# A change to a kernel

A Trainium2 kernel in raw Bass. Each change is traced through the code before it is run; then its result is given, and at the end why.

## The inputs

From the reference program:

~~~python
D_MODEL = 1024
BATCH = 1
SEQ = 512
DEPTH = 1
GRID_W = 64
D_CONV = 512
CONV_K = 31
NA_HEADS = 8
NA_HEAD_DIM = 64
D_NA = NA_HEADS * NA_HEAD_DIM
D_IN = 2 * D_CONV + 3 * D_NA
D_MIX = D_CONV + D_NA
WIN_H = 8
WIN_W = 16
QB = WIN_W
KBW = 2 * WIN_W
N_COL_BLOCKS = GRID_W // QB
N_EXPERTS = 32
TOP_K = 4
D_FF = D_MODEL
SWIGLU_LIMIT = 7.0
SWIGLU_ALPHA = 1.702
MOE_BLOCK = 128
EPS = 1e-5
kernel_name = "hybrid_conformer_conv_natten2d_moe_encoder"
_drawn_inputs = setup_inputs
def setup_inputs(seed: int = 0) -> dict:
    key = jax.random.key(seed)
    ks = jax.random.split(key, 22)
    def nrm(k, shape, scale):
        return jax.random.normal(k, shape, jnp.float32) * scale
    return {
        "x": nrm(ks[0], (BATCH, SEQ, D_MODEL), 1.0),
        "g_mix": 1.0 + nrm(ks[1], (DEPTH, D_MODEL), 0.02),
        "w_in": nrm(ks[2], (DEPTH, D_MODEL, D_IN), D_MODEL ** -0.5),
        "b_in": nrm(ks[3], (DEPTH, D_IN), 0.01),
        "conv_w": nrm(ks[4], (DEPTH, CONV_K, D_CONV), CONV_K ** -0.5),
        "conv_b": nrm(ks[5], (DEPTH, D_CONV), 0.01),
        "ln_g": 1.0 + nrm(ks[6], (DEPTH, D_CONV), 0.02),
        "ln_b": nrm(ks[7], (DEPTH, D_CONV), 0.01),
        "rpb": nrm(ks[8], (DEPTH, NA_HEADS, 2 * WIN_H - 1, 2 * WIN_W - 1), 0.02),
        "w_out": nrm(ks[9], (DEPTH, D_MIX, D_MODEL), D_MIX ** -0.5),
        "b_out": nrm(ks[10], (DEPTH, D_MODEL), 0.01),
        "g_ffn": 1.0 + nrm(ks[11], (DEPTH, D_MODEL), 0.02),
        "w_router": nrm(ks[12], (DEPTH, D_MODEL, N_EXPERTS), D_MODEL ** -0.5),
        "b_router": nrm(ks[13], (DEPTH, N_EXPERTS), 0.01),
        "w_gate": nrm(ks[14], (DEPTH, N_EXPERTS, D_MODEL, D_FF), D_MODEL ** -0.5),
        "b_gate": nrm(ks[15], (DEPTH, N_EXPERTS, D_FF), 0.01),
        "w_up": nrm(ks[16], (DEPTH, N_EXPERTS, D_MODEL, D_FF), D_MODEL ** -0.5),
        "b_up": nrm(ks[17], (DEPTH, N_EXPERTS, D_FF), 0.01),
        "w_down": nrm(ks[18], (DEPTH, N_EXPERTS, D_FF, D_MODEL), D_FF ** -0.5),
        "b_down": nrm(ks[19], (DEPTH, N_EXPERTS, D_MODEL), 0.01),
        "g_final": 1.0 + nrm(ks[20], (D_MODEL,), 0.02),
    }
def setup_inputs(seed=0):
    import zlib
    import numpy as np
    out = dict(_drawn_inputs(seed))
    spreads = {}
    factors = {'ln_b': 4.794,
     'rpb': 4.608,
     'b_gate': 8.0,
     'b_up': 8.0,
     'b_down': 8.0,
     'g_final': 8.702,
     'b_in': 2.667}
    for name, (base, spread) in spreads.items():
        noise = np.random.default_rng([zlib.crc32(name.encode()), seed]).standard_normal(out[name].shape)
        drawn = base * np.exp(spread * noise) if base else spread * noise
        out[name] = __import__('jax').numpy.asarray(drawn.astype(out[name].dtype))
    for name, factor in factors.items():
        out[name] = (out[name] * factor).astype(out[name].dtype)
    return out
~~~

## The kernel

This version passes the check below. Parts that the changes do not touch are left out, as marked.

~~~python
import numpy as np
import concourse.bass as bass
from concourse import mybir
from contextlib import ExitStack
F32 = mybir.dt.float32
F32R = mybir.dt.float32r
BF16 = mybir.dt.bfloat16
I32 = mybir.dt.int32
U32 = mybir.dt.uint32
ALU = mybir.AluOpType
ACT = mybir.ActivationFunctionType
AX = mybir.AxisListType
P = 128
SEQ, D_MODEL = 512, 1024
# ... lines 15 to 21 left out
N_EXPERTS, TOP_K, D_FF = 32, 4, 1024
# ... lines 23 to 25 left out
KD = D_MODEL // P
# ... lines 27 to 32 left out
SMALL = CAP // 2
# ... lines 34 to 38 left out
NJ = NQ * TOP_K
UNITS = 7
PIECES, PIECE = 12, 2048
KPP = PIECE // D_MODEL
# ... lines 43 to 48 stand in the diff
def encoder_kernel(nc, x, g_mix, w_in, b_in, conv_w, conv_b, ln_g, ln_b, rpb, w_out, b_out,
                   g_ffn, w_router, b_router, w_gate, b_gate, w_up, b_up, w_down, b_down,
                   g_final, out):
    ctx = ExitStack()
    with ctx:
        def sem(name):
            return ctx.enter_context(nc.semaphore(name))
# ... lines 56 to 59 left out
        def area(name, shape, dt=F32):
            at = free[0]
# ... lines 62 to 66 left out
        def over(name, at, word, shape, dt=F32R):
# ... lines 68 to 79 left out
        w_raw = [over(f"w_raw{i}", *piece_at[i], [P, PIECE], F32) for i in range(PIECES)]
        w_low = [over(f"w_low{i}", *piece_at[i], [P, PIECE]) for i in range(PIECES)]
        bias_gu = over("bias_gu", v_at, 1024, [P, D_MODEL])
        bias_d = over("bias_d", a_at, 1024, [P, D_MODEL])
        xT_high = over("xT_high", k_at, 0, [P, 2, 4 * CAP])
        xT_low = over("xT_low", k_at, 1024, [P, 2, 4 * CAP])
        x0T_high = over("x0T_high", m_at, 1024, [P, 2, 4 * CAP])
        x0T_low = over("x0T_low", m_at, 2048, [P, 2, 4 * CAP])
        hT_high = over("hT_high", m_at, 2048, [P, 2, 4 * CAP])
        hT_low = over("hT_low", m_at, 3072, [P, 2, 4 * CAP])
        xS = over("xS", k_at, 0, [P, KD, 2, SMALL])
        hS = over("hS", m_at, 2048, [P, KD, 2, SMALL])
        fold_g = over("fold_g", t_at, 0, [SMALL, D_MODEL])
        fold_u = over("fold_u", q_at, 0, [SMALL, D_MODEL])
        fold_d = over("fold_d", m_at, 1024, [SMALL, D_MODEL])
# ... lines 95 to 105 left out
        before = area_m[:, 1792:1920]
# ... lines 107 to 123 left out
        def split_parts(g):
            if g >= 16:
                ks = slice(2 * (g - 16), 2 * (g - 16) + 2)
                return unit(5)[:, ks, :], v_high[:, ks, :], win_low[4][:, ks, :]
            place, c = groups[g]
            cols = slice(c * P, (c + 1) * P)
            high = glu_high[:, g % 4] if g < 8 else q0_high[:, :, :] if g == 8 else (q_high, k_high)[place - 3][:, c]
# ... lines 131 to 188 left out
        first_slot, pos_i, slot = (over(name, t_at, 2048 + NJ * i, [P, NJ], I32)
# ... lines 190 to 193 left out
        earlier = area_t[:, 2128 + 4 * NJ:2128 + 4 * NJ + 64].rearrange("p (n a b) -> p n a b", n=NQ, a=TOP_K)
# ... lines 195 to 198 left out
        key_col, n_below, not_first, is_small, place_2, place = (area_k[:, 96 + i:97 + i] for i in range(6))
# ... lines 200 to 209 left out
        sel_gate = over("sel_gate", mean_at, 0, [P, CAP])
        sel_up = over("sel_up", v_at, 0, [P, CAP])
        half_gate = over("half_gate", v_at, 640, [P, CAP])
        half_up = over("half_up", v_at, 768, [P, CAP])
# ... lines 214 to 221 left out
        small = sb("small", [P, 24])
# ... lines 223 to 237 left out
        pair = [ctx.enter_context(nc.psum_tensor(f"pair{i}", [P, 1024], F32)) for i in range(4)]
        bank = [pair[i // 2][:, 512 * (i % 2):512 * (i % 2 + 1)] for i in range(8)]
# ... lines 240 to 242 left out
        raw_piece = [sem(f"raw_piece{i}") for i in range(PIECES)]
# ... lines 244 to 322 left out
        xg_transposed = sem("xg_transposed")
        high_ready = sem("high_ready")
        low_ready = sem("low_ready")
        piece_used = sem("piece_used")
        sel_in_ready = sem("sel_in_ready")
        gate_rows_ready = sem("gate_rows_ready")
        gate_rows_turned = sem("gate_rows_turned")
        gate_cols_ready = sem("gate_cols_ready")
        late_gates_ready = sem("late_gates_ready")
        late_rows_known = sem("late_rows_known")
# ... lines 333 to 346 left out
        xT_high_ready = sem("xT_high_ready")
        xT_low_ready = sem("xT_low_ready")
        silu_done = sem("silu_done")
        u_limited = sem("u_limited")
# ... lines 351 to 353 left out
        hT_low_ready = sem("hT_low_ready")
        y_ready = sem("y_ready")
        y_stored = sem("y_stored")
# ... lines 357 to 373 left out
        def piece_src(i, e):
            return w_rows[i // 4][e, :, (i % 4) * PIECE:(i % 4 + 1) * PIECE]
# ... lines 376 to 382 left out
        OUT_BANKS = ((0, 1), (2, 3), (4, 6), (5, 7))
# ... lines 384 to 387 left out
        MEAN_AT, CENTRE_AT, SQUARE_AT, BOUT_AT, TURN_AT = 16, 19, 20, 23, 23
# ... lines 389 to 392 left out
        def turned_at(i, behind):
            at = [10, TURN_AT, 26, 34]
# ... lines 395 to 397 left out
        def _(sp):
            for n in range(NQ):
                sp.dma_start(h[:, n, :], x_blocks[n]).then_inc(x_loaded[n], 16)
            sp.dma_start(stage[0:20, 0, :], b_in[0].rearrange("(c p) -> c p", p=P)).then_inc(stage_loaded, 16)
            sp.dma_start(stage[0:CONV_K * CC, 1, :],
                         conv_w[0].rearrange("k (c p) -> (k c) p", p=P)).then_inc(stage_loaded, 16)
            for n in range(NQ):
                sp.wait_ge(x_loaded[n], 16)
            for i, col in enumerate((1, 0, 2, 3, 4)):
                sp.dma_start(unit(1 + i), win_v[:, :, col * HALF:(col + 1) * HALF]).then_inc(win_loaded[i], 16)
            spare = y_rows[LATE * CAP:, :].rearrange("(p i) (j f) -> p (i j) f", p=CAP, f=HALF)
            sp.wait_ge(zeros_ready, 1)
            sp.dma_start(spare, zeros[0:CAP].unsqueeze(1).to_broadcast([CAP, spare.shape[1], spare.shape[2]])).then_inc(y_stored, 16)
            sp.wait_ge(rpb_tile_loaded, 16)
            for c in range(QB):
                sp.dma_start(rpb_pad[c], rpb_tile[:, :]).then_inc(rpb_stored, 16)
            sp.wait_ge(rpb_stored, 16 * QB)
            copy_size = (HEADS * RPB_H + 1) * RPB_PITCH
            for pair in range(HEADS // 2):
                if pair:
                    sp.wait_ge(tables_ready, 8 * pair)
                for r in range(N_ROWS):
# ... lines 420 to 422 left out
                    sp.dma_start(raw_bias[r::N_ROWS, :, :], src).then_inc(raw_loaded, 16)
                if pair == 0:
                    halves = y_rows[0:LATE * CAP, :].rearrange("(m s i) (j f) -> (i j) m s f", s=4, i=SMALL, f=HALF)[:, :, 2, :]
                    sp.dma_start(halves, zeros.unsqueeze(1).to_broadcast([P, LATE // 2, HALF])).then_inc(halves_zeroed, 16)
            def load(i, e):
                sp.dma_start(w_raw[i][:, :], piece_src(i, e)).then_inc(raw_piece[i], 16)
            sp.wait_ge(proj_done, 12)
            sp.dma_start(unit(1), wout_v[:, :, HALF:]).then_inc(wout_loaded[1], 16)
            sp.wait_ge(proj_done, 20)
            sp.dma_start(unit(6), wout_v[:, :, 0:HALF]).then_inc(wout_loaded[0], 16)
            sp.dma_start(bout_raw, bass.AP(b_out.tensor, b_out.offset, [[0, 64], [1, D_MODEL]])).then_inc(bout_loaded, 16)
            for i in range(3):
                load(i, 0)
            sp.wait_ge(wout_done, 2 * NQ)
            for i in range(3, 5):
                load(i, 0)
# ... lines 439 to 445 stand in the diff
                load(i, e)
# ... lines 447 to 467 stand in the diff
            trips = sp.value_load(n_ovf[0:1, 0:1], min_val=0, max_val=MAX_OVERFLOW)
            with sp.If(trips > 0):
                sp.wait_ge(late_added, NQ)
                with sp.Fori(0, trips) as t:
                    e = sp.value_load(ovf_exp[0:1, bass.ds(t, 1)], min_val=0, max_val=N_EXPERTS - 1)
                    for i in range(PIECES):
                        reload(i, e, EXTRA_BASE - PIECES + PIECES * t + i)
            for n in range(NQ):
                sp.wait_ge(final_ready, n + 1)
                sp.dma_start(out_blocks[n], out_tile[n]).then_inc(out_stored, 16)
            sp.wait_ge(out_stored, 16 * NQ)
        @block.gpsimd
        def _(pool):
# ... lines 481 to 484 left out
            g.memset(before, 1.0).then_inc(consts_ready, 1)
# ... lines 486 to 497 left out
            g.tensor_copy(before_b[:, :], before).then_inc(consts_ready, 1)
# ... lines 499 to 535 left out
            def expert_at(b):
                return pool.value_load(order[0:1, bass.ds(b, 1)], min_val=0, max_val=N_EXPERTS - 1)
# ... lines 538 to 599 left out
        def _(act):
# ... lines 601 to 619 left out
            def win_high_part(g):
                loaded, high, _ = split_parts(g)
# ... lines 622 to 664 left out
            def wout_high_part(p):
                half, c = WOUT_PARTS[p]
                act.wait_ge(wout_loaded[half], 16)
                ks = slice(2 * c, 2 * c + 2)
# ... lines 669 to 717 left out
            def high_part(i, b, at):
                act.wait_ge(raw_piece[i], 16 * (b + 1))
                if not (isinstance(at, int) and at < HIGH_RING):
                    act.wait_ge(piece_used, at - AHEAD)
                s.copy(w_high[:, i % HIGH_RING, :], w_raw[i][:, :]).then_inc(high_ready, 1)
# ... lines 723 to 756 left out
            def high_last(c, at):
                act.wait_ge(raw_piece[UP + c], 16 * (N_EXPERTS + 1))
                act.wait_ge(piece_used, at - AHEAD)
                s.copy(w_high[:, (DOWN + c) % HIGH_RING, :], w_raw[UP + c][:, :]).then_inc(high_ready, 1)
# ... lines 761 to 775 left out
            s.copy(bias_d[:, :], bias_stage).then_inc(bias_high, 1)
            def rows_out(b, at, unstored=0):
                act.wait_ge(y_stored, 16 * (b + 1 - unstored))
                act.wait_ge(piece_used, at)
                s.copy(y_sb[0:CAP, :], pair[2][0:CAP, :]).then_inc(y_ready, 1)
                act.wait_ge(y_ready, b + 1 - unstored)
                act.dma_start(y_rows[bass.ds(b * CAP, CAP), :], y_sb[0:CAP, :]).then_inc(y_stored, 16)
            def rows_out_small(b, count):
                act.wait_ge(folded, count)
                s.copy(y_sb[SMALL:CAP, :], pair[2][SMALL:CAP, :]).then_inc(y_ready, 1)
                act.wait_ge(y_ready, b + 1)
                act.dma_start(y_rows[bass.ds(b * CAP + SMALL, SMALL), :], y_sb[SMALL:CAP, :]).then_inc(y_stored, 16)
            def fold_copy(to, of, at):
                act.wait_ge(piece_used, at)
                s.copy(to[:, :], of[0:SMALL, :]).then_inc(fold_copied, 1)
            def late_high_part(i, at, of):
                act.wait_ge(piece_used, at)
                s.activation(late_high[i][:, :], of[:, :], ACT.Identity, scale=row_gate[:, i:i + 1]).then_inc(late_high_ready, 1)
            def silu(b, at):
                act.wait_ge(piece_used, at)
                if not (isinstance(b, int) and b == 0):
                    act.wait_ge(h_tok_ready, b)
                s.activation(g_silu, pair[0][0:CAP, :], ACT.Silu, scale=SWIGLU_ALPHA).then_inc(silu_done, 1)
            def silu_small(b, count):
                act.wait_ge(folded, count)
                s.activation(g_silu[SMALL:, :], pair[0][SMALL:CAP, :], ACT.Silu, scale=SWIGLU_ALPHA).then_inc(silu_done, 1)
            def turned():
                return pair[3][:, :].rearrange("p (b t) -> p b t", b=2)[:, :, 0:4 * CAP]
            def turned_small():
                return pair[3][:, :].rearrange("p (k t) -> p k t", k=KD)[:, :, SMALL:CAP]
# ... lines 806 to 833 stand in the diff
                    if i == 2:
# ... lines 835 to 850 stand in the diff
                    if i + AHEAD < DOWN:
                        high_part(i + AHEAD, j + 1, base + i + AHEAD)
                    elif i + AHEAD < PIECES:
                        high_part(i + AHEAD, j, base + i + AHEAD)
                    else:
# ... lines 856 to 867 stand in the diff
                high_part(at % DOWN, at // DOWN, at)
                if i == UP:
                    silu(0, UP)
                    xS_part(1)
            act_even(0, 0)
            with act.Fori(0, N_EXPERTS // 2 - 2) as jj:
# ... lines 874 to 880 stand in the diff
            act.wait_ge(hT_low_ready, N_EXPERTS)
            late_high_part(1, EXTRA_BASE, pair[0])
            act.wait_ge(overflow_ready, 2)
            trips = act.value_load(n_ovf[0:1, 0:1], min_val=0, max_val=MAX_OVERFLOW)
            with act.If(trips > 0):
                act.wait_ge(late_added, NQ)
                xT_high_part(N_EXPERTS)
                with act.Fori(0, trips) as t:
                    base, b = PIECES * t + EXTRA_BASE, t + N_EXPERTS
                    for i in range(DOWN):
                        high_extra(i, t, base + i)
                    silu(b, base + UP)
                    for i in range(DOWN, PIECES):
# ... lines 894 to 904 left out
        def _(dve):
# ... lines 906 to 933 left out
            for n in range(NQ + 1):
# ... lines 935 to 940 left out
                if n:
# ... lines 942 to 945 left out
                    for half, high_done in enumerate((xnT_dve, xnT_act)):
                        dve.wait_ge(high_done, n)
                        ks = slice(4 * half, 4 * half + 4)
# ... lines 949 to 956 left out
            def win_low_part(g):
                loaded, high, low = split_parts(g)
# ... lines 959 to 1043 left out
            def wout_low_part(p):
                half, c = WOUT_PARTS[p]
                ks = slice(2 * c, 2 * c + 2)
# ... lines 1047 to 1111 left out
            def low_part(i, at):
                dve.wait_ge(high_ready, at + 1)
                v.tensor_tensor(w_low[i][:, :], w_raw[i][:, :], w_high[:, i % HIGH_RING, :].bitcast(F32),
                                ALU.subtract).then_inc(low_ready, 1)
            low_part(0, 0)
            dve.wait_ge(bias_high, 2)
            v.tensor_tensor(bias_gu[32:64, :], bias_stage[32:64, :], bias_gu[32:64, :].bitcast(F32),
                            ALU.subtract).then_inc(bias_split, 1)
            v.scalar_tensor_tensor(bias_gu[96:128, :], bias_stage[96:128, :], 1.0, bias_gu[96:128, :].bitcast(F32),
                                   ALU.add, ALU.subtract).then_inc(bias_split, 1)
# ... lines 1122 to 1144 left out
            def low_last(c, at):
                dve.wait_ge(high_ready, at + 1)
                v.tensor_tensor(w_low[UP + c][:, :], w_raw[UP + c][:, :], w_high[:, (DOWN + c) % HIGH_RING, :].bitcast(F32),
                                ALU.subtract).then_inc(low_ready, 1)
# ... lines 1149 to 1153 left out
            def wide(ap, n):
                return ap.unsqueeze(2).to_broadcast([ap.shape[0], ap.shape[1], n])
            def across(ap, n):
                return ap.unsqueeze(1).to_broadcast([ap.shape[0], n, ap.shape[1]])
# ... lines 1158 to 1165 stand in the diff
            then(v.tensor_tensor(exp_1h, across(iota_f[:, 0:N_EXPERTS], NJ), wide(place_j[:, :], N_EXPERTS), ALU.is_equal))
            with nc.allow_low_precision(reason="zeros and ones"):
                v.tensor_reduce(chosen[:, :, :], exp_1h.rearrange("p (n j) e -> p n e j", j=TOP_K), AX.X, ALU.add).then_inc(chosen_ready, 1)
            dve.wait_ge(chosen_ready, 1)
# ... lines 1170 to 1190 left out
            v.tensor_scalar(sorted_rhs[:, 2, :], iota_f[:, 0:N_EXPERTS], place, c_flt[:, 2:3], ALU.is_equal, ALU.mult).then_inc(sorted_ready, 1)
# ... lines 1192 to 1264 left out
            def split_down_bias():
                dve.wait_ge(bias_high, 3)
                v.tensor_tensor(bias_d[32:64, :], bias_stage[32:64, :], bias_d[32:64, :].bitcast(F32),
                                ALU.subtract).then_inc(bias_split, 1)
            def dense_gates():
# ... lines 1270 to 1277 left out
                v.tensor_tensor(gate_rows[:, :, 64:96], gate_row, gate_rows[:, :, 0:32].bitcast(F32),
                                ALU.subtract).then_inc(gate_rows_ready, 1)
            def hT_low_part(b, high=hT_high, low=hT_low):
                dve.wait_ge(hT_high_ready, b + 1)
                v.scalar_tensor_tensor(low[:, :, :], turned(), 1.0 / SWIGLU_ALPHA, high[:, :, :].bitcast(F32),
                                       ALU.mult, ALU.subtract).then_inc(hT_low_ready, 1)
            def limit_up(b, at):
                dve.wait_ge(piece_used, at)
                v.tensor_scalar(u_lim, pair[1][0:CAP, :], SWIGLU_LIMIT + 1.0, 1.0 - SWIGLU_LIMIT,
                                ALU.min, ALU.max).then_inc(u_limited, 1)
            def hidden(b):
                dve.wait_ge(u_limited, b + 1)
                dve.wait_ge(silu_done, b + 1)
                if not (isinstance(b, int) and b == 0):
                    dve.wait_ge(h_transposed, b)
                v.scalar_tensor_tensor(h_tok, g_silu, SILU_TOP, u_lim, ALU.min, ALU.mult).then_inc(h_tok_ready, 1)
# ... lines 1294 to 1301 stand in the diff
                                       ALU.mult, ALU.subtract).then_inc(hT_low_ready, 1)
            def limit_up_small(b, count):
                dve.wait_ge(folded, count)
                v.tensor_scalar(u_lim[SMALL:, :], pair[1][SMALL:CAP, :], SWIGLU_LIMIT + 1.0, 1.0 - SWIGLU_LIMIT,
                                ALU.min, ALU.max).then_inc(u_limited, 1)
            def hidden_small(b):
                dve.wait_ge(u_limited, b + 1)
                dve.wait_ge(silu_done, b + 1)
# ... lines 1310 to 1351 stand in the diff
                n_ranked[0] += 1
                ins.then_inc(rank_step, 1)
                dve.wait_ge(rank_step, n_ranked[0])
            def order_experts():
# ... lines 1356 to 1372 left out
            for i in range(DOWN):
                at = i + AHEAD
# ... lines 1375 to 1386 left out
                if i == 4:
                    dve.wait_ge(bias_split, 3)
                    dve.wait_ge(gate_rows_turned, 1)
                    v.tensor_copy(gate_cols[:, :, :], bank[4].rearrange("p (n t) -> p n t", n=NQ)).then_inc(gate_cols_ready, 1)
# ... lines 1391 to 1393 left out
            def know(ins):
                known[0] += 1
                ins.then_inc(late_rows_known, 1)
                dve.wait_ge(late_rows_known, known[0])
            def late_onehots():
                know(v.tensor_reduce(row_gate, bank[5][:, COLS:COLS + 4].rearrange("p (b s) -> p b s", b=2), AX.X, ALU.add))
                know(v.tensor_copy(row_tok, tok_tab[:, LATE:N_EXPERTS]))
                for n in range(NQ):
                    know(v.tensor_scalar(row_tile[:, :, n], row_tok, -float(n * P), None, ALU.add))
                dve.wait_ge(silu_done, 1)
                v.tensor_tensor(late_1h[:, :, :, :].rearrange("p b n t -> p (b n) t"), across(iota_f[:, :], 2 * NQ),
                                wide(row_tile.rearrange("p b n -> p (b n)"), P), ALU.is_equal).then_inc(late_1h_ready, 1)
            def add_row(k):
                r, n = row_order[k]
                i = n * TOP_K + r
                dve.wait_ge(rows_back[k % ROW_SEMS], 16 * (k // ROW_SEMS + 1))
                if k:
                    dve.wait_ge(combined, k)
# ... lines 1412 to 1423 stand in the diff
                v.scalar_tensor_tensor(late_low[i][:, :], of[:, :], row_gate[:, i:i + 1], late_high[i][:, :].bitcast(F32),
                                       ALU.mult, ALU.subtract).then_inc(late_low_ready, 1)
            late_low_part(0, pair[2])
            for k in range(5, 9):
                add_row(k)
            late_low_part(1, pair[0])
# ... lines 1430 to 1432 left out
            late_sum = [pair[1], pair[2], pair[3], pair[0]]
# ... lines 1434 to 1465 left out
        def _(pe):
# ... lines 1467 to 1490 left out
            for g in range(16):
# ... lines 1492 to 1498 left out
                _, high, low = split_parts(g)
# ... lines 1500 to 1548 left out
            def project_attn(n):
# ... lines 1550 to 1553 left out
                for half in range(2):
                    to = bank[OUT_BANKS[n][half]][:, :]
# ... lines 1556 to 1560 left out
            def project_conv(n):
# ... lines 1562 to 1564 left out
                for half in range(2):
                    to = bank[OUT_BANKS[n][half]][:, :]
# ... lines 1567 to 1660 left out
            def transpose_x(b):
                pe.wait_ge(xg_loaded, 16 * (b + 1))
                for k in range(KD):
                    last = t.transpose(bank[6 + k // 4][:, (k % 4) * CAP:(k % 4 + 1) * CAP], xg[0:CAP, k::KD],
                                       ident[0:CAP, 0:CAP])
                last.then_inc(xg_transposed, 1)
            def transpose_h(b):
                pe.wait_ge(h_tok_ready, b + 1)
                for k in range(KD):
# ... lines 1670 to 1679 stand in the diff
                        hi, lo = w_high[:, i % HIGH_RING, cols], w_low[i][:, cols]
                        t.matmul(to[half], tok_high, hi, start=(opens and kk == 0), stop=False)
# ... lines 1682 to 1691 stand in the diff
                        t.matmul(to[half], rows, w_high[:, i % HIGH_RING, cols], start=(opens and kk == 0), stop=False)
                        last = t.matmul(to[half], rows, w_low[i][:, cols], start=False, stop=(k == KD - 1))
                last.then_inc(piece_used, 1)
            def fold(rows, to, count):
                pe.wait_ge(fold_copied, count)
                for half in range(2):
                    last = t.matmul(to[half], shift_down[:, :], rows[:, half * HALF:(half + 1) * HALF], start=False, stop=True,
                                    skip_group_check=True)
                last.then_inc(folded, 1)
            def turn_gates():
                pe.wait_ge(gate_rows_ready, 1)
                for n in range(NQ):
                    last = t.transpose(bank[4][:, n * P:(n + 1) * P], gate_rows[:, n, :].bitcast(F32), ident[:, :])
                last.then_inc(gate_rows_turned, 1)
            def add_bias(to, sel, rows):
# ... lines 1707 to 1746 stand in the diff
                    pe.wait_ge(late_rows_known, 1)
# ... lines 1748 to 1775 stand in the diff
            turn_gates()
            up(0, UP, high=x0T_high, low=x0T_low, between=lambda: transpose_x(1))
            pe_even(0, 0)
            with pe.Fori(0, N_EXPERTS // 2 - 2) as jj:
                pe_odd(2 * jj + 1)
                pe_even(2 * jj + 2, jj + 1)
            pe_odd(N_EXPERTS - 3)
            gate(N_EXPERTS - 1, TAIL - PIECES, turn=N_EXPERTS - 2, fold_down=3 * (N_EXPERTS // 2 - 1))
            up(N_EXPERTS - 1, TAIL - PIECES + UP)
            down(N_EXPERTS - 2, TAIL - PIECES + DOWN, turn=N_EXPERTS - 1)
            pe.wait_ge(silu_done, N_EXPERTS)
            down(N_EXPERTS - 1, TAIL, place=UP, to=G_TO, high=xT_high, low=xT_low)
# ... lines 1788 to 1800 left out
            pe.wait_ge(u_limited, N_EXPERTS)
# ... lines 1802 to 1841 left out
~~~

## The check

Each version is built for the chip and then run in the instruction-level simulator with its race detector on. The run must end, and the outputs must be finite and agree with the reference within bounds. A version can fail by a data race, a semaphore race, a deadlock, NaN or inf, wrong values, a read of memory that it has not written, or a refusal by the build. The simulator fills memory that was never written with NaN and refuses most reads of bytes that still belong to an earlier tile. The race detector takes semaphore waits and drains, with what follows from them, as order. Queue order serves between TensorE's matmuls and transposes, except in the row-tile case below; on another engine it does not order a compute instruction's write after an earlier compute instruction's read, whatever the distance. It also counts as data races, when nothing orders them, two engines on one PSUM bank and 32-partition quadrant, reads included; two matmuls from different row tiles of one tiling mode into one bank and quadrant; and two Pool instructions in which different Q7 cores both read or both write the same 16 partitions, the cores being counted from each operand's start partition. A wait on an engine's compute instruction covers its earlier compute instructions. Most reads of SBUF or PSUM bytes last written under another tensor's name are refused, padding included.

## Change 1, to the kernel above

~~~diff
--- before.py
+++ after.py
@@ -43,6 +43,8 @@
 HIGH_RING = 4
 AHEAD = HIGH_RING - 1
 GATE, UP, DOWN = 0, 4, 8
+ORDER = (0, 1, 2, 3, 4, 5, 8, 9, 6, 7, 10, 11)
+X_FIRST, UP_DONE = 7, 10
 SILU_TOP = float(SWIGLU_ALPHA * SWIGLU_LIMIT / (1.0 + np.exp(-SWIGLU_ALPHA * SWIGLU_LIMIT)))
 TAIL = 8 + PIECES * (N_EXPERTS - 1)
 EXTRA_BASE = PIECES * N_EXPERTS
@@ -439,7 +441,7 @@
             sp.wait_ge(xn2_stored, 16 * NQ)
             sp.wait_ge(xn2_transposed, 2 * NQ)
             sp.wait_ge(xg_loaded, 16)
-            for i in (5, 6, 7, 8, 9, 11):
+            for i in (5, 6, 7, 11):
                 load(i, 0)
             def reload(i, e, at):
                 sp.wait_ge(piece_used, at + 1)
@@ -447,21 +449,29 @@
             def expert_at(b):
                 return sp.value_load(order[0:1, bass.ds(b, 1)], min_val=0, max_val=N_EXPERTS - 1)
             sp.wait_ge(order_ready, 1)
+            def load_for(slot, e, before):
+                part = ORDER[slot]
+                sp.dma_start(w_raw[slot][:, :], piece_src(part, e if part < DOWN else before)).then_inc(raw_piece[slot], 16)
             second = expert_at(1)
+            for i in (8, 9):
+                load_for(i, second, 0)
             for i in range(GATE, DOWN):
                 if i == UP:
                     sp.wait_ge(overflow_ready, 2)
                     sp.wait_ge(gate_rows_ready, 1)
                     load(10, 0)
-                reload(i, second, i)
-            with sp.Fori(0, N_EXPERTS - 2) as j:
+                sp.wait_ge(piece_used, i + 1)
+                load_for(i, second, 0)
+            with sp.Fori(0, N_EXPERTS - 3) as j:
+                before = expert_at(j + 1)
                 e = expert_at(j + 2)
-                for i in range(DOWN):
-                    reload(i, e, PIECES * j + 8 + i)
-                e = expert_at(j + 1)
-                for i in range(DOWN, PIECES):
-                    reload(i, e, PIECES * j + 8 + i)
+                for i in range(PIECES):
+                    sp.wait_ge(piece_used, PIECES * j + 8 + i + 1)
+                    load_for(i, e, before)
+            before = expert_at(N_EXPERTS - 2)
             final = expert_at(N_EXPERTS - 1)
+            for i in range(PIECES):
+                reload(i, final if i < DOWN else before, PIECES * (N_EXPERTS - 3) + 8 + i)
             for c in range(4):
                 sp.wait_ge(piece_used, PIECES * (N_EXPERTS - 2) + 8 + UP + c + 1)
                 sp.dma_start(w_raw[UP + c][:, :], piece_src(DOWN + c, final)).then_inc(raw_piece[UP + c], 16)
@@ -806,28 +816,33 @@
             def hS_part(b):
                 act.wait_ge(h_transposed, b + 1)
                 s.mul(hS[:, :, 1, :], turned_small(), 1.0 / SWIGLU_ALPHA).then_inc(hT_high_ready, 1)
-            def xS_part(b):
+            def xS_part(b, ks=slice(0, KD), incs=2):
                 act.wait_ge(xg_transposed, b + 1)
-                s.copy(xS[:, :, 1, :], turned_small()).then_inc(xT_high_ready, 1)
+                s.copy(xS[:, ks, 1, :], turned_small()[:, ks, :]).then_inc(xT_high_ready, incs)
             def hT_high_part(b, into=hT_high):
                 act.wait_ge(h_transposed, b + 1)
                 s.mul(into[:, :, :], turned(), 1.0 / SWIGLU_ALPHA).then_inc(hT_high_ready, 1)
             def xT_high_part(b, into=xT_high):
                 act.wait_ge(xg_transposed, b + 1)
-                s.copy(into[:, :, :], turned()).then_inc(xT_high_ready, 1)
-            def act_even(j, h, last=False):
+                s.copy(into[:, :, :], turned()).then_inc(xT_high_ready, 2)
+            def x_half(b, second, small, up_done=None):
+                act.wait_ge(xg_transposed, b + 1)
+                if second:
+                    act.wait_ge(piece_used, up_done)
+                if small:
+                    ks = slice(KD // 2 * second, KD // 2 * (second + 1))
+                    s.copy(xS[:, ks, 1, :], turned_small()[:, ks, :]).then_inc(xT_high_ready, 1)
+                else:
+                    s.copy(xT_high[:, second, :], turned()[:, second, :]).then_inc(xT_high_ready, 1)
+            def act_even(j, h):
                 base = PIECES * j + 8
                 for i in range(PIECES):
-                    if last and i == DOWN + 2:
-                        hT_high_part(N_EXPERTS - 1, xT_high)
                     if i + AHEAD < DOWN:
                         high_part(i + AHEAD, j + 1, base + i + AHEAD)
                     elif i + AHEAD < PIECES:
                         high_part(i + AHEAD, j, base + i + AHEAD)
-                    elif not last:
+                    else:
                         high_part(i + AHEAD - PIECES, j + 2, base + i + AHEAD)
-                    else:
-                        high_last(i + AHEAD - PIECES, base + i + AHEAD)
                     if i == 0 and not (isinstance(j, int) and j == 0):
                         act.wait_ge(y_stored, 16 * j)
                         fold_copy(fold_d, pair[2], base)
@@ -835,16 +850,36 @@
                         hT_high_part(j)
                     if i == 3 and not (isinstance(j, int) and j == 0):
                         rows_out_small(j - 1, 3 * h)
-                    if last and i == UP:
-                        silu(j + 1, base + UP)
-                    if not last and i == UP:
+                    if i == UP:
                         act.wait_ge(h_tok_ready, j + 1)
                         fold_copy(fold_g, pair[0], base + UP)
-                    if not last and i == UP + 2:
+                    if i == X_FIRST:
+                        x_half(j + 2, 0, False)
+                    if i == X_FIRST + 1:
                         silu_small(j + 1, 3 * h + 1)
-                    if not last and i == DOWN:
-                        fold_copy(fold_u, pair[1], base + DOWN)
-                        xT_high_part(j + 2)
+                    if i == UP_DONE:
+                        fold_copy(fold_u, pair[1], base + UP_DONE)
+                        x_half(j + 2, 1, False, base + UP_DONE)
+            def act_last(j, h):
+                base = PIECES * j + 8
+                for i in range(PIECES):
+                    if i == DOWN + 2:
+                        hT_high_part(N_EXPERTS - 1, xT_high)
+                    if i + AHEAD < DOWN:
+                        high_part(i + AHEAD, j + 1, base + i + AHEAD)
+                    elif i + AHEAD < PIECES:
+                        high_part(i + AHEAD, j, base + i + AHEAD)
+                    else:
+                        high_last(i + AHEAD - PIECES, base + i + AHEAD)
+                    if i == 0:
+                        act.wait_ge(y_stored, 16 * j)
+                        fold_copy(fold_d, pair[2], base)
+                    if i == 2:
+                        hT_high_part(j)
+                    if i == 3:
+                        rows_out_small(j - 1, 3 * h)
+                    if i == UP:
+                        silu(j + 1, base + UP)
             def act_odd(j, turn_small=True):
                 base = PIECES * j + 8
                 for i in range(PIECES):
@@ -856,12 +891,14 @@
                         high_part(i + AHEAD - PIECES, j + 2, base + i + AHEAD)
                     if i == 0:
                         rows_out(j - 1, base)
-                    if i == 2:
+                    if i == 3:
                         hS_part(j)
                     if i == UP:
                         silu(j + 1, base + UP)
-                    if i == DOWN:
-                        (xS_part if turn_small else xT_high_part)(j + 2)
+                    if i == X_FIRST:
+                        x_half(j + 2, 0, turn_small)
+                    if i == UP_DONE:
+                        x_half(j + 2, 1, turn_small, base + UP_DONE)
             xT_high_part(0, x0T_high)
             for i in range(DOWN):
                 at = i + AHEAD
@@ -874,7 +911,7 @@
                 act_odd(2 * jj + 1)
                 act_even(2 * jj + 2, jj + 1)
             act_odd(N_EXPERTS - 3, turn_small=False)
-            act_even(N_EXPERTS - 2, N_EXPERTS // 2 - 1, last=True)
+            act_last(N_EXPERTS - 2, N_EXPERTS // 2 - 1)
             act.wait_ge(y_stored, 16 * (LATE + 1))
             late_high_part(0, TAIL, pair[2])
             high_last(3, TAIL + 3)
@@ -1158,8 +1195,8 @@
             def turned():
                 return pair[3][:, :].rearrange("p (b t) -> p b t", b=2)[:, :, 0:4 * CAP]
             def xT_low_part(b, high=xT_high, low=xT_low):
-                dve.wait_ge(xT_high_ready, b + 1)
-                v.tensor_tensor(low[:, :, :], turned(), high[:, :, :].bitcast(F32), ALU.subtract).then_inc(xT_low_ready, 1)
+                dve.wait_ge(xT_high_ready, 2 * b + 2)
+                v.tensor_tensor(low[:, :, :], turned(), high[:, :, :].bitcast(F32), ALU.subtract).then_inc(xT_low_ready, 2)
             dve.wait_ge(route_step, NQ)
             dve.wait_ge(ss2_ready, NQ)
             then(v.tensor_copy(place_j[:, :].rearrange("p (n j) -> p n j", j=TOP_K), top_idx[:, :, 0:TOP_K]))
@@ -1294,8 +1331,17 @@
             def turned_small():
                 return pair[3][:, :].rearrange("p (k t) -> p k t", k=KD)[:, :, SMALL:CAP]
             def xS_low_part(b):
-                dve.wait_ge(xT_high_ready, b + 1)
-                v.tensor_tensor(xS[:, :, 0, :], turned_small(), xS[:, :, 1, :].bitcast(F32), ALU.subtract).then_inc(xT_low_ready, 1)
+                dve.wait_ge(xT_high_ready, 2 * b + 2)
+                v.tensor_tensor(xS[:, :, 0, :], turned_small(), xS[:, :, 1, :].bitcast(F32), ALU.subtract).then_inc(xT_low_ready, 2)
+            def x_low_half(b, second, small):
+                dve.wait_ge(xT_high_ready, 2 * b + 1 + second)
+                if small:
+                    ks = slice(KD // 2 * second, KD // 2 * (second + 1))
+                    v.tensor_tensor(xS[:, ks, 0, :], turned_small()[:, ks, :], xS[:, ks, 1, :].bitcast(F32),
+                                    ALU.subtract).then_inc(xT_low_ready, 1)
+                else:
+                    v.tensor_tensor(xT_low[:, second, :], turned()[:, second, :], xT_high[:, second, :].bitcast(F32),
+                                    ALU.subtract).then_inc(xT_low_ready, 1)
             def hS_low_part(b):
                 dve.wait_ge(hT_high_ready, b + 1)
                 v.scalar_tensor_tensor(hS[:, :, 0, :], turned_small(), 1.0 / SWIGLU_ALPHA, hS[:, :, 1, :].bitcast(F32),
@@ -1310,42 +1356,49 @@
                 dve.wait_ge(h_transposed, b)
                 v.scalar_tensor_tensor(h_tok[SMALL:, :], g_silu[SMALL:, :], SILU_TOP, u_lim[SMALL:, :],
                                        ALU.min, ALU.mult).then_inc(h_tok_ready, 1)
-            def dve_odd(j, turn_small=True):
+            def dve_odd(j, h, turn_small=True):
+                base = PIECES * j + 8
+                for i in range(PIECES):
+                    low_part((i + AHEAD) % PIECES, base + i + AHEAD)
+                    if i == 0:
+                        limit_up_small(j, 3 * h + 2)
+                    if i == 1:
+                        hidden_small(j)
+                    if i == 3:
+                        hS_low_part(j)
+                    if i == X_FIRST:
+                        x_low_half(j + 2, 0, turn_small)
+                    if i == UP_DONE:
+                        limit_up(j + 1, base + UP_DONE)
+                        hidden(j + 1)
+                        x_low_half(j + 2, 1, turn_small)
+            def dve_even(j):
                 base = PIECES * j + 8
                 for i in range(PIECES):
                     low_part((i + AHEAD) % PIECES, base + i + AHEAD)
                     if i == 2:
-                        hS_low_part(j)
-                    if i == DOWN:
-                        limit_up(j + 1, base + DOWN)
-                        (xS_low_part if turn_small else xT_low_part)(j + 2)
-                    if i == DOWN + 1:
-                        hidden(j + 1)
-            def dve_even(j, h, last=False):
+                        hT_low_part(j)
+                    if i == X_FIRST:
+                        x_low_half(j + 2, 0, False)
+                    if i == UP_DONE:
+                        x_low_half(j + 2, 1, False)
+                    if isinstance(j, int) and j == 0 and i == 4:
+                        late_onehots()
+            def dve_last(j):
                 base = PIECES * j + 8
                 for i in range(PIECES):
                     if i + AHEAD < PIECES:
                         low_part(i + AHEAD, base + i + AHEAD)
-                    elif not last:
-                        low_part(i + AHEAD - PIECES, base + i + AHEAD)
                     else:
                         low_last(i + AHEAD - PIECES, base + i + AHEAD)
                     if i == 2:
                         hT_low_part(j)
-                    if last and i == DOWN:
+                    if i == DOWN:
                         limit_up(j + 1, base + DOWN)
                         hidden(j + 1)
-                    if last and i == DOWN + 1:
+                    if i == DOWN + 1:
                         hT_low_part(j + 1, xT_high, xT_low)
-                    if not last and i == DOWN:
-                        xT_low_part(j + 2)
-                    if not last and i == DOWN + 2:
-                        limit_up_small(j + 1, 3 * h + 2)
-                    if not last and i == DOWN + 3:
-                        hidden_small(j + 1)
-                    if isinstance(j, int) and j == 0 and i == 4:
-                        late_onehots()
-                    if last and i in ROW_AT:
+                    if i in ROW_AT:
                         add_row(ROW_AT[i])
             n_ranked = [0]
             def ranked(ins):
@@ -1412,12 +1465,12 @@
                 v.scalar_tensor_tensor(h[:, n, :], row_buf[k % ROW_BUFS], gate_of_rank[:, i:i + 1], h[:, n, :],
                                        ALU.mult, ALU.add).then_inc(combined, 1)
             ROW_AT = {0: 0, 4: 1, 6: 2, 7: 3, DOWN + 2: 4}
-            dve_even(0, 0)
+            dve_even(0)
             with dve.Fori(0, N_EXPERTS // 2 - 2) as jj:
-                dve_odd(2 * jj + 1)
-                dve_even(2 * jj + 2, jj + 1)
-            dve_odd(N_EXPERTS - 3, turn_small=False)
-            dve_even(N_EXPERTS - 2, N_EXPERTS // 2 - 1, last=True)
+                dve_odd(2 * jj + 1, jj)
+                dve_even(2 * jj + 2)
+            dve_odd(N_EXPERTS - 3, N_EXPERTS // 2 - 2, turn_small=False)
+            dve_last(N_EXPERTS - 2)
             low_last(3, TAIL + 3)
             def late_low_part(i, of):
                 dve.wait_ge(late_high_ready, i + 1)
@@ -1670,10 +1723,10 @@
                     last = t.transpose(bank[6 + k // 4][:, (k % 4) * CAP:(k % 4 + 1) * CAP], h_tok[:, k::KD],
                                        ident[0:CAP, 0:CAP])
                 last.then_inc(h_transposed, 1)
-            def piece(i, at, high, low, to, opens=False):
+            def piece(i, at, high, low, to, opens=False, part=None):
                 pe.wait_ge(low_ready, at + 1)
                 for kk in range(KPP):
-                    k = KPP * (i % 4) + kk
+                    k = KPP * (i % 4 if part is None else part) + kk
                     tok_high, tok_low = (m[:, k // 4, (k % 4) * CAP:(k % 4 + 1) * CAP] for m in (high, low))
                     for half in range(2):
                         cols = slice(kk * D_MODEL + half * HALF, kk * D_MODEL + (half + 1) * HALF)
@@ -1682,10 +1735,10 @@
                         t.matmul(to[half], tok_high, lo, start=False, stop=False)
                         last = t.matmul(to[half], tok_low, hi, start=False, stop=(k == KD - 1))
                 last.then_inc(piece_used, 1)
-            def piece_small(i, at, both, to, opens=False):
+            def piece_small(i, at, both, to, part, opens=False):
                 pe.wait_ge(low_ready, at + 1)
                 for kk in range(KPP):
-                    k = KPP * (i % 4) + kk
+                    k = KPP * part + kk
                     rows = both[:, k, :, :].rearrange("p a t -> p (a t)")
                     for half in range(2):
                         cols = slice(kk * D_MODEL + half * HALF, kk * D_MODEL + (half + 1) * HALF)
@@ -1707,40 +1760,32 @@
                 for half in range(2):
                     t.matmul(to[half], sel[:, :], rows[:, half * HALF:(half + 1) * HALF], start=True, stop=False)
             G_TO, U_TO, D_TO = ([bank[i][0:CAP, :], bank[i + 1][0:CAP, :]] for i in (0, 2, 4))
-            def gate(b, base, turn=None, high=xT_high, low=xT_low, between=None, fold_down=None, small=False):
+            def gate(b, base, turn=None, high=xT_high, low=xT_low, between=None, fold_down=None):
                 pe.wait_ge(sel_in_ready, b + 1)
                 if not (isinstance(b, int) and b == 0):
                     pe.wait_ge(silu_done, b)
                 else:
                     pe.wait_ge(route_step, NQ + 14)
                     pe.wait_ge(table_ready, 1)
-                add_bias(G_TO, half_gate if small else sel_gate, bias_gu)
-                pe.wait_ge(xT_low_ready, b + 1)
+                add_bias(G_TO, sel_gate, bias_gu)
+                pe.wait_ge(xT_low_ready, 2 * b + 2)
                 for i in range(4):
-                    if small:
-                        piece_small(GATE + i, base + i, xS, G_TO)
-                    else:
-                        piece(GATE + i, base + i, high, low, G_TO)
+                    piece(GATE + i, base + i, high, low, G_TO)
                     if i == 1 and fold_down is not None:
                         fold(fold_d, D_TO, fold_down)
                     if i == 1 and turn is not None:
                         transpose_h(turn)
                     if i == 1 and between is not None:
                         between()
-            def up(b, base, high=xT_high, low=xT_low, between=None, fold_gate=None, small=False):
+            def up(b, base, high=xT_high, low=xT_low, between=None):
                 if not (isinstance(b, int) and b == 0):
                     pe.wait_ge(u_limited, b)
-                add_bias(U_TO, half_up if small else sel_up, bias_gu)
+                add_bias(U_TO, sel_up, bias_gu)
                 for i in range(4):
-                    if small:
-                        piece_small(UP + i, base + i, xS, U_TO)
-                    else:
-                        piece(UP + i, base + i, high, low, U_TO)
-                    if i == 1 and fold_gate is not None:
-                        fold(fold_g, G_TO, fold_gate)
+                    piece(UP + i, base + i, high, low, U_TO)
                     if i == 1 and between is not None:
                         between()
-            def down(b, base, place=DOWN, to=D_TO, turn=None, unstored=0, high=hT_high, low=hT_low, fold_up=None, small=False):
+            def down(b, base, place=DOWN, to=D_TO, turn=None, unstored=0, high=hT_high, low=hT_low):
                 pe.wait_ge(hT_low_ready, b + 1)
                 if isinstance(b, int) and b == 0:
                     pe.wait_ge(gate_cols_ready, 1)
@@ -1748,28 +1793,71 @@
                 elif to is D_TO:
                     pe.wait_ge(y_ready, b - unstored)
                 for i in range(4):
-                    if small:
-                        piece_small(place + i, base + i, hS, to, opens=(i == 0))
-                    else:
-                        piece(place + i, base + i, high, low, to, opens=(i == 0))
-                    if i == 1 and fold_up is not None:
-                        fold(fold_u, U_TO, fold_up)
+                    piece(place + i, base + i, high, low, to, opens=(i == 0))
                     if i == 1 and turn is not None:
                         transpose_h(turn)
+            def free_for_gate(b):
+                pe.wait_ge(sel_in_ready, b + 1)
+                pe.wait_ge(silu_done, b)
+            def free_for_down(b):
+                pe.wait_ge(hT_low_ready, b + 1)
+                if isinstance(b, int) and b == 0:
+                    pe.wait_ge(gate_cols_ready, 1)
+                    pe.wait_ge(late_rows_known, 1)
+                else:
+                    pe.wait_ge(y_ready, b)
             def pe_even(j, h):
                 base = PIECES * j + 8
-                gate(j + 1, base, turn=j, small=True, fold_down=None if isinstance(j, int) and j == 0 else 3 * h)
-                up(j + 1, base + UP, small=True, fold_gate=3 * h + 1)
+                free_for_gate(j + 1)
+                add_bias(G_TO, half_gate, bias_gu)
+                for i in range(4):
+                    if i == 0:
+                        pe.wait_ge(xT_low_ready, 2 * (j + 1) + 1)
+                    piece_small(i, base + i, xS, G_TO, i)
+                    if i == 1:
+                        if not (isinstance(j, int) and j == 0):
+                            fold(fold_d, D_TO, 3 * h)
+                        pe.wait_ge(xT_low_ready, 2 * (j + 1) + 2)
+                        transpose_h(j)
+                pe.wait_ge(u_limited, j + 1)
+                add_bias(U_TO, half_up, bias_gu)
+                for i in range(2):
+                    piece_small(4 + i, base + 4 + i, xS, U_TO, i)
                 pe.wait_ge(hT_low_ready, j + 1)
                 transpose_x(j + 2)
-                down(j, base + DOWN, fold_up=3 * h + 2)
+                free_for_down(j)
+                for i in range(2):
+                    piece(6 + i, base + 6 + i, hT_high, hT_low, D_TO, opens=(i == 0), part=i)
+                    if i == 0:
+                        fold(fold_g, G_TO, 3 * h + 1)
+                for i in range(2):
+                    piece_small(8 + i, base + 8 + i, xS, U_TO, 2 + i)
+                for i in range(2):
+                    piece(10 + i, base + 10 + i, hT_high, hT_low, D_TO, part=2 + i)
+                fold(fold_u, U_TO, 3 * h + 2)
             def pe_odd(j):
                 base = PIECES * j + 8
-                gate(j + 1, base, turn=j)
-                up(j + 1, base + UP)
+                free_for_gate(j + 1)
+                add_bias(G_TO, sel_gate, bias_gu)
+                for i in range(4):
+                    if i % 2 == 0:
+                        pe.wait_ge(xT_low_ready, 2 * (j + 1) + 1 + i // 2)
+                    piece(i, base + i, xT_high, xT_low, G_TO, part=i)
+                    if i == 2:
+                        transpose_h(j)
+                pe.wait_ge(u_limited, j + 1)
+                add_bias(U_TO, sel_up, bias_gu)
+                for i in range(2):
+                    piece(4 + i, base + 4 + i, xT_high, xT_low, U_TO, part=i)
                 pe.wait_ge(hT_low_ready, j + 1)
                 transpose_x(j + 2)
-                down(j, base + DOWN, small=True)
+                free_for_down(j)
+                for i in range(2):
+                    piece_small(6 + i, base + 6 + i, hS, D_TO, i, opens=(i == 0))
+                for i in range(2):
+                    piece(8 + i, base + 8 + i, xT_high, xT_low, U_TO, part=2 + i)
+                for i in range(2):
+                    piece_small(10 + i, base + 10 + i, hS, D_TO, 2 + i)
             transpose_x(0)
             pe.wait_ge(bias_split, 2)
             gate(0, 0, high=x0T_high, low=x0T_low, between=table)
~~~

### Trace

1. The diff, hunk by hunk.
- Constants: ORDER maps 12 slots to weight parts; X_FIRST=7 and UP_DONE=10 are added.
- SP: slots 8, 9 start with up parts 2, 3 of `second`; slots 6, 7 are refilled with down parts 0, 1 of the earlier block. The loop is 29 trips, then an old-order refill, then the tail. Touches `raw_piece`, `w_raw`.
- ACT: x turns into `xS`/`xT_high` by halves, `xT_high_ready` counts 2 per block, `act_last` is split off, and `hS_part`, `silu_small`, `fold_u` move.
- DVE: `xT_low_ready` counts 2 per block, `x_low_half` is added, `limit_up_small`/`hidden_small` move into `dve_odd`, `dve_last` is split off.
- PE: `part` argument; `pe_even`/`pe_odd` interleave up with down. Banks: G 0-1, U 2-3, D 4-5, turns 6-7.

2. Do slots and parts agree? ORDER gives slot 6→part 8, 7→9, 8→6, 9→7, 10→10, 11→11. `piece_src` takes rows `i % 4`, so slots 6, 7 hold down 0, 1; 8, 9 up 2, 3; 10, 11 down 2, 3. PE uses `part=i` at 6, 7 and `2 + i` at 8, 9 and 10, 11. They match. The ring index is slot%4 and base=12j+8 is a multiple of 4, so `w_high` agrees with ACT, DVE and PE.

3. Which expert? For j=0, slots 0..5 and 8, 9 come from `second`, slots 6, 7 from expert 0, and 10, 11 from expert 0 through `load(10,0)` and `load(11,0)`. PE runs gate/up of block 1 and down of block 0. SP trip j (0..28) fills `expert_at(j+2)` for gate/up and `expert_at(j+1)` for down, used at j+1. The refill after the loop waits at 12·29+8+i and loads `final`, with `expert_at(30)` for i≥8, in plain order, which `gate`, `up`, `down` at TAIL-PIECES=368 read. Agreed.

4. `raw_piece` counts. Slots 0..7: 1+1+29+1=32 loads, and `high_last` on slots 4..7 wants 16·33 after the tail. Slots 8..11: 1+29+1=31; `act_last` asks b=30, 16·31. At j=0 slot 8 asks 16, its first load. Each refill waits `piece_used` at+1, and PE's `low_ready` wait covers the ACT and DVE reads of that slot. `w_low` shares the bytes and is covered too.

5. New counts of x semaphores. `xT_high_part` and `xS_part` add 2, halves add 1 each. Block 0 reaches 2, block 1 reaches 4, x_half(2) gives 5 and 6. `pe_odd(1)` waits 5, then 6; `gate(31)` waits 64. The overflow call for block 32 wants 66=64+2; the inner turns of that loop are left out. Would an increment of 2 be refused? The Trainium skill's overview says compute semaphores increment by 1, which states no limit on a larger step clearly; this is a residual doubt, not a shown failure.

6. Does the early x half overwrite live operands? `transpose_h` and `turned_small` fit only CAP=128, SMALL=64. `xT_high` is words 0..1023 of k_at, `xT_low` 1024..2047, `xS` 0..1023. Half 0 is words 0..511, in `xS` k=0..3. Even j: up parts 0, 1 read k=0..3 at base+4, base+5, then `transpose_x(j+2)` follows; ACT waits `xg_transposed`, which covers those matmuls. Up parts 2, 3 read k=4..7 (512..1023); the second half waits `piece_used` base+10, so base+9 is finished. Odd j: up parts 2, 3 read `xT_high[:,1]` and `xT_low[:,1]`; early writes go to half 0 only, also with `turn_small=False` at j=29. DVE's halves follow ACT's through `xT_high_ready`.

7. Banks 6, 7. `transpose_x(j+2)` follows `hT_low_ready >= j+1`. The next `transpose_h` must follow both x reads: `pe_even` waits `2 * (j + 1) + 2` just before it; `pe_odd` waits the same at i=2, before the transpose. While DVE reads half 0 in bank 6, ACT reads half 1 in bank 7, so no shared bank. Closed.

8. Interleaved accumulation. U and D groups are open together but in different banks, and the Trainium skill on PSUM says `first_mm` clears one bank's bits. D opens only at slot 6; `opens` is false at slots 10, 11. `stop` falls at k=7. The fold of G sits between D pieces, on banks 0-1.

9. Folds. j=0: `fold_g` 1, `fold_u` 2; j=2: 3, 4, 5, matching 3h, 3h+1, 3h+2. `fold_u` is copied after `piece_used` base+10. j=28 ends at 44; last `fold_down` is 45. `dve_odd(j, h)` waits 3h+2 of even j-1; for j=29, h=14, 44. Agreed.

10. Does the moved `limit_up_small` deadlock? PE's U bias in `pe_odd(j)` waits `u_limited >= j+1`, raised at DVE i=0 after low base+3. `transpose_h(j)` follows piece 2 and wants `hidden_small(j)` at DVE i=1, after low base+4, whose high part needs `piece_used` base+1 only. ACT's `hS_part` at i=3 needs `piece_used` base+3 before it; PE has completed piece 2 by then. Slot 6 needs low base+6, made before `hS_low_part`. ACT i=7 needs `piece_used` base+7, slot 6, which comes after `transpose_x`, so x_half waits on something already issued. ACT i=8 wants `fold_g`, issued after slot 6 with the copy made at i=4. ACT i=10 needs base+10, and lows through base+9 exist. No cycle.

11. WAR on DVE's and ACT's own buffers. `limit_up(j+1)` overwrites `u_lim` read by `hidden_small(j)`: its `piece_used` base+10 wait follows `transpose_h(j)`, which waited `h_tok_ready`. `limit_up_small(j)` waits `folded`, after `transpose_h(j-1)`. `silu` waits `h_tok_ready`; `silu_small` follows ACT's `h_tok_ready` wait at i=4. `hidden_small` waits `h_transposed`. Ordered.

12. D and the first trip. Slot 6 comes earlier than old slot 8. `free_for_down` keeps `gate_cols_ready`, `late_rows_known` at j=0 and `y_ready >= j` otherwise. `late_onehots` at DVE i=4 needs only ACT high base+7, ready at `piece_used` base+4. `rows_out_small` (ACT i=3) follows `fold_d`, issued after piece 1. `hT_high`/`hS` overwrites follow `h_transposed`, queued after the last down matmuls.

13. Last block. `act_last` and `dve_last` keep the old branches: `silu` at UP, `limit_up` at DOWN, `high_last` and `low_last` at i≥9, rows. `gate(31)` waits silu_done 31, and `up` waits u_limited 31, raised in `dve_odd(29)`.

14. Forecast. The riskiest new access is ACT's first x half written over `xS`/`xT_high` while up parts 2, 3 are pending; the `xg_transposed` wait and the split at k=4, with `piece_used` base+10 for the rest, close it. What remains is the left-out Pool and overflow lines and the increment of 2. The version is expected to pass.

Verdict before the run: it passes the check (chance of passing: 81 in 100).

### Result

The version passed the check. It also gave the right result on a Trainium2 chip.

## Why change 1 passed

A near version failed with a data race:

~~~text
PsumBankConflict: PSUM bank conflict (core 0): PE WRITE(pair3) and the earlier DVE READ(pair3) both use PSUM bank 7, partitions 0-31, and nothing orders them: the earlier instruction is DVE instruction #527 and engine PE is only synchronized with DVE instructions through #526.
Prior Instruction I-3052 : DVE TensorTensor wait:S[xT_high_ready]>=R[DVE_tmp_3049] out=[dt.float32r@xS_91_set+512:[[1024, 128], [128, 4], [1, 64]]] in=[dt.float32@pair3_set+576:[[1024, 128], [128, 4], [1, 64]], dt.float32@xS_91_set+576:[[1024, 128], [128, 4], [1, 64]]] op=AluOpType.subtract  update:S[xT_low_ready]++1
[cut]
~~~

From that version to this one:

~~~diff
--- before.py
+++ after.py
@@ -1812,10 +1812,11 @@
                 add_bias(G_TO, half_gate, bias_gu)
                 for i in range(4):
-                    if i % 2 == 0:
-                        pe.wait_ge(xT_low_ready, 2 * (j + 1) + 1 + i // 2)
+                    if i == 0:
+                        pe.wait_ge(xT_low_ready, 2 * (j + 1) + 1)
                     piece_small(i, base + i, xS, G_TO, i)
-                    if i == 1 and not (isinstance(j, int) and j == 0):
-                        fold(fold_d, D_TO, 3 * h)
                     if i == 1:
+                        if not (isinstance(j, int) and j == 0):
+                            fold(fold_d, D_TO, 3 * h)
+                        pe.wait_ge(xT_low_ready, 2 * (j + 1) + 2)
                         transpose_h(j)
                 pe.wait_ge(u_limited, j + 1)
~~~

The easiest place to break is the reuse of PSUM banks 6 and 7 in `pe_even`. The x half-reads of block j+1 leave those banks on DVE, and `transpose_h(j)` writes both.

The near version waited `2 * (j + 1) + 1` before piece 0 and `2 * (j + 1) + 2` only at `i == 2`, while `transpose_h(j)` stood at `i == 1`. For j=2 PE had waited for 7, wrote banks 6 and 7, and asked for 8 afterwards.

The message fits. The DVE read is `pair3_set+576` = 512+64, in bank 7. Its output is `xS_91_set+512`, four k blocks of 64, which is the second half in `x_low_half` (`small` true). PE was ordered only through #526, and the read is #527. The message names only `PE WRITE(pair3)`; in `pe_even` the only write to those banks between the two waits is `transpose_h(j)`.

Here `pe.wait_ge(xT_low_ready, 2 * (j + 1) + 2)` stands directly before `transpose_h(j)`. That DVE read raises the semaphore, and it waited for ACT's copies through `xT_high_ready`, so both readers are finished. `pe_odd` makes the same wait at i=2, ahead of its transpose at i=2.

The rule that two engines on one bank and quadrant need an order comes from the stated check and the message; the Trainium skill's PSUM page also calls it a hardware error.

The trace in hindsight. Step 7 decided it: it demanded that the next `transpose_h` follow both x reads and quoted the wait that the near version placed too late. Step 14 ranked the SBUF overwrite of `xS`/`xT_high` as riskiest, but the near run broke on PSUM bank 7.

Step 12 is false in "needs only ACT high base+7": `late_onehots` also has `dve.wait_ge(silu_done, 1)`, met by `silu(0, UP)` before `act_even`, so its conclusion stands.

Step 5's doubt about an increment of 2 is settled for this kernel: the version built, passed the simulator, and gave the right result on the chip. The overflow path's wait for 66 rests on partly left-out lines.

To carry over. When one completion wait is split into halves, check that every later write to the PSUM banks being read, not just the consumer of the copied data, comes after the wait for the last half that reads the bank written.
